# A change to a kernel

A Trainium2 kernel in raw Bass. Each change is traced through the code before it is run; then its result is given, and at the end why.

## The inputs

From the reference program:

~~~python
D_MODEL = 1024
BATCH = 1
SEQ = 256
DEPTH = 2
HEAD_DIM = 64
N_HEADS = D_MODEL // HEAD_DIM
H_DSA = N_HEADS // 2
H_FOX = N_HEADS - H_DSA
D_LATENT = D_MODEL // 8
H_IDX = 8
D_IDX = 64
TOPK_MAX = 256
Q_BLOCK = 128
D_FF = ((8 * D_MODEL // 3 + 127) // 128) * 128
N_BUCKETS = 32
MAX_DISTANCE = 128
EPS = 1e-6
NEG = -1e30
kernel_name = 'hybrid_dsa_fox_macaron'
_drawn_inputs = setup_inputs
def setup_inputs(seed: int = 0) -> dict:
    key = jax.random.key(seed)
    ks = jax.random.split(key, 20)
    in_width = H_DSA * HEAD_DIM + D_LATENT + H_IDX * D_IDX + D_IDX + H_IDX + 3 * H_FOX * HEAD_DIM + H_FOX
    f32 = jnp.float32
    def nrm(k, shape, fan_in):
        return jax.random.normal(k, shape, f32) * (fan_in ** -0.5)
    def gain(k, shape):
        return 1.0 + 0.05 * jax.random.normal(k, shape, f32)
    return {
        'x': jax.random.normal(ks[0], (BATCH, SEQ, D_MODEL), f32),
        'ffn1_norm': gain(ks[1], (DEPTH, D_MODEL)),
        'ffn1_gate': nrm(ks[2], (DEPTH, D_MODEL, D_FF), D_MODEL),
        'ffn1_up': nrm(ks[3], (DEPTH, D_MODEL, D_FF), D_MODEL),
        'ffn1_down': nrm(ks[4], (DEPTH, D_FF, D_MODEL), D_FF),
        'mix_norm': gain(ks[5], (DEPTH, D_MODEL)),
        'w_in': nrm(ks[6], (DEPTH, D_MODEL, in_width), D_MODEL),
        'b_forget': 2.0 + 3.0 * jax.random.uniform(ks[7], (DEPTH, H_FOX), f32),
        'ckv_norm': gain(ks[8], (DEPTH, D_LATENT)),
        'w_uk': nrm(ks[9], (DEPTH, D_LATENT, H_DSA, HEAD_DIM), D_LATENT),
        'w_uv': nrm(ks[10], (DEPTH, D_LATENT, H_DSA, HEAD_DIM), D_LATENT),
        'w_out': nrm(ks[11], (DEPTH, D_MODEL, D_MODEL), D_MODEL),
        'ffn2_norm': gain(ks[12], (DEPTH, D_MODEL)),
        'ffn2_gate': nrm(ks[13], (DEPTH, D_MODEL, D_FF), D_MODEL),
        'ffn2_up': nrm(ks[14], (DEPTH, D_MODEL, D_FF), D_MODEL),
        'ffn2_down': nrm(ks[15], (DEPTH, D_FF, D_MODEL), D_FF),
        'rel_bias': 0.5 * jax.random.normal(ks[16], (N_BUCKETS, H_DSA), f32),
        'final_norm': gain(ks[17], (D_MODEL,)),
    }
def setup_inputs(seed=0):
    import zlib
    import numpy as np
    out = dict(_drawn_inputs(seed))
    spreads = {}
    factors = {}
    for name, (base, spread) in spreads.items():
        noise = np.random.default_rng([zlib.crc32(name.encode()), seed]).standard_normal(out[name].shape)
        drawn = base * np.exp(spread * noise) if base else spread * noise
        out[name] = __import__('jax').numpy.asarray(drawn.astype(out[name].dtype))
    for name, factor in factors.items():
        out[name] = (out[name] * factor).astype(out[name].dtype)
    return out
~~~

## The kernel

This version passes the check below. Parts that the changes do not touch are left out, as marked.

~~~python
from contextlib import ExitStack
import numpy as np
import concourse.bass as bass
from concourse import mybir
F32 = mybir.dt.float32
F32R = mybir.dt.float32r
BF16 = mybir.dt.bfloat16
ALU = mybir.AluOpType
ACT = mybir.ActivationFunctionType
P = 128
D = 1024
S = 256
S3 = 3 * P
DEPTH = 2
NB = S // P
KT = D // P
HD = 64
NH = 8
TOPK = S // 4
DFF = ((8 * D // 3 + P - 1) // P) * P
NF = DFF // P
NBUCKET = 32
MAXDIST = 128
EPS = 1e-6
# ... lines 25 to 29 left out
UNIT = 1024
FRONT = 2 * UNIT
CHUNK = 3 * UNIT
MIXC = 12
LC = 2 * NF + MIXC
NCHUNK = DEPTH * LC
TAB = 384
TINY = 8
KW = HD + 2 * NH
MIX_USED = [(KT * (P + KW), TINY), (FRONT, UNIT), (FRONT, UNIT), (FRONT, UNIT), (FRONT, UNIT), (FRONT, UNIT),
            (FRONT, TINY), (FRONT, UNIT), (UNIT, TINY), (FRONT, UNIT), (FRONT, UNIT), (UNIT, UNIT)]
NEXT = [(MIX_USED[0], MIX_USED[1][0]), ((FRONT, UNIT), FRONT)] * (DEPTH - 1) + [(MIX_USED[0], MIX_USED[1][0]), ((0, 0), 0)]
KI, QI, KA, QA, FX = 0, 1, 5, 9, 13
NFEAT = 21
# ... lines 44 to 50 left out
C_CM = C_GN + DEPTH * NG
# ... lines 52 to 55 left out
def trunk(nc, x, stream, final_gain, consts, rel_bias, out, table):
    with ExitStack() as ctx:
        def sb(name, shape, dt=F32):
            return ctx.enter_context(nc.sbuf_tensor(name, shape, dt))
# ... lines 60 to 64 left out
        X = sb("X", [P, NB, D])
# ... lines 66 to 74 left out
        ms = sb("ms", [P, NB])
        rstd = sb("rstd", [P, NB])
        mhalf = sb("mhalf", [P, NB])
        fgain = sb("fgain", [P, D])
# ... lines 79 to 81 left out
        hhi = sb("hhi", [P, 2, S], F32R)
        hlo = sb("hlo", [P, 2, S], F32R)
# ... lines 84 to 87 left out
        feat = sb("feat", [P, NFEAT, S])
        xn = feat[:, NFEAT - 9:NFEAT - 1, :].rearrange("p a t -> p (a t)").rearrange("p (b d) -> p b d", b=NB)
        val = sb("val", [P, NB, D])
        gsum, usum, glo, ulo = (val[:, i // 2, i % 2 * 512:i % 2 * 512 + 512].rearrange("p (a t) -> p a t", a=2)
                                for i in range(4))
# ... lines 93 to 99 stand in the diff
        az = sb("az", [P, NB, NH])
        mz = sb("mz", [P, NB, NH])
        ez = sb("ez", [P, NB, NH])
        lz = sb("lz", [P, NB, NH])
        logf = sb("logf", [P, NB, NH])
        logf_hi = sb("logf_hi", [P, NB, NH], F32R)
# ... lines 106 to 129 left out
        gains_all = cst[:, C_GN:C_CM].rearrange("p (l g) -> p l g", l=DEPTH)
# ... lines 131 to 135 left out
        onehot_r = ohi[0:NBUCKET, 0:2, :].rearrange("p a t -> p (a t)")[:, 0:TAB]
        rbhi, rblo = (olo[0:NBUCKET, 0, i * NH:(i + 1) * NH] for i in range(2))
        tab = prT[0:NH, 0, :]
        ps = ctx.enter_context(nc.psum_tensor("ps", [P, 8, 512], F32))
        GU = 4
        ROWS_FFN, ROWS_MIX = 2, 7
# ... lines 142 to 150 stand in the diff
        tlo = [t[:, i, :] for t in (ur, ht) for i in range(2)]
        tsum = [val[:, i // 2, D // 2 + i % 2 * S:D // 2 + (i % 2 + 1) * S] for i in range(4)]
        front_in, back_in = sems("front_in0 front_in1"), sems("back_in0 back_in1")
        lead_in, x_in = sems("lead_in0 lead_in1 lead_in2"), sems("x_in0 x_in1")
        lead_hi, id_in = sems("lead_hi id_in")
        table_in, const_in, rb_in, fgain_in = sems("table_in const_in rb_in fgain_in")
        table_out, bias_in, out_done = sems("table_out bias_in out_done")
        half_set, nident_set, rb_set, tab_mm, tab_sb = sems(
            "half_set nident_set rb_set tab_mm tab_sb")
        hi_front, hi_back = sems("hi_front hi_back")
        w_front, w_back = sems("w_front w_back")
        front_done, back_done = sems("front_done back_done")
        x_ready, ss_out, ms_out, rstd_out, diag_out, rows_mm, rows_out = sems(
            "x_ready ss_out ms_out rstd_out diag_out rows_mm rows_out")
# ... lines 165 to 167 left out
        sig_out, hg_out, h_out, hhi_out, hlo_out, acc_mm = sems("sig_out hg_out h_out hhi_out hlo_out acc_mm")
        feat_mm, feat_out, ka_out, qi_out, wo_mm = sems("feat_mm feat_out ka_out qi_out wo_mm")
        tlo_out, tsum_out, scaled_out = sems("tlo_out tsum_out scaled_out")
        part_out, xg_out, fin_act = sems("part_out")[0], sems("xg_out0 xg_out1"), sems("fin_act")[0]
# ... lines 172 to 184 left out
        (fin_out,) = sems("fin_out")
# ... lines 186 to 193 left out
        def _(sp):
            sp.dma_start(X[:, 0, :], x[:, 0, :]).then_inc(x_in[0], 16)
            sp.dma_start(X[:, 1, :], x[:, 1, :]).then_inc(x_in[1], 16)
            for g, at in ((0, slice(0, 512)), (1, slice(512, UNIT)), (2, slice(UNIT, FRONT))):
                sp.dma_start(raw[:, 0, at], stream[0, :, at]).then_inc(lead_in[g], 16)
            def load_front(s, i):
                sp.dma_start(raw[:, s, 0:FRONT], stream[bass.ds(i * 2 + s, 1), :, 0:FRONT].rearrange(
                    "a p n -> (a p) n")).then_inc(front_in[s], 16)
            def load_back(s, i):
                sp.dma_start(raw[:, s, FRONT:CHUNK], stream[bass.ds(i * 2 + s, 1), :, FRONT:CHUNK].rearrange(
                    "a p n -> (a p) n")).then_inc(back_in[s], 16)
            def reload(i):
                for s in range(2):
                    sp.wait_ge(w_front, (i * 2 + s - 1) * 2)
                    load_front(s, i)
                    sp.wait_ge(w_back, i * 2 + s - 1)
                    load_back(s, i)
            load_front(1, 0)
            load_back(0, 0)
            load_back(1, 0)
            sp.dma_start(cst[:, C_CM:C_U], consts[:, C_CM:C_U]).then_inc(const_in, 16)
            sp.dma_start(tri_raw, consts[:, C_U:NC]).then_inc(tri_in, 16)
# ... lines 216 to 227 stand in the diff
            nc.gpsimd.memset(mhalf[:], -0.5).then_inc(half_set, 1)
            pool.wait_ge(half_set, 1)
            def power(n):
                for b in range(NB):
                    pool.wait_ge(ms_out, n * NB + b + 1)
                    nc.gpsimd.tensor_tensor(rstd[:, b:b + 1], ms[:, b:b + 1], mhalf[:, b:b + 1],
                                            ALU.pow).then_inc(rstd_out, 1)
            def split_front(l, m, half):
                k = NF + m
                s, at = k % 2, slice(half * UNIT, (half + 1) * UNIT)
# ... lines 238 to 241 left out
            def split_back(l, k):
                s, at = k % 2, slice(FRONT, CHUNK)
                if chunk(l, k):
                    pool.wait_ge(w_back, chunk(l, k))
                pool.wait_ge(hi_back, chunk(l, k) + 1)
                nc.gpsimd.tensor_tensor(wlo[:, s, at], raw[:, s, at], whi[:, s, at].bitcast(F32),
                                        ALU.subtract).then_inc(w_back, 1)
            def scale(l, t0, t1):
                for t in range(t0, t1):
                    pool.wait_ge(tsum_out, l * NWIDE + (t + 1))
                    nc.gpsimd.tensor_tensor(feat[:, QA + t, :], tsum[t % 4], rows[:, :], ALU.mult).then_inc(scaled_out, 1)
            def share(l, hh):
# ... lines 254 to 257 left out
                for b, at, m in ((0, slice(0, P), P), (1, slice(P, S3), S)):
                    t = nc.gpsimd.tensor_tensor(pr[:, s, at], pr[:, s, at], rinv[:, b, hh:hh + 1].to_broadcast([P, m]),
                                                ALU.mult)
# ... lines 261 to 263 left out
            nc.gpsimd.tensor_copy(rbhi, rb).then_inc(rb_set, 1)
            nc.gpsimd.tensor_copy(onehot_r, onehot).then_inc(rb_set, 1)
            pool.wait_ge(rb_set, 2)
            nc.gpsimd.tensor_tensor(rblo, rb, rbhi.bitcast(F32), ALU.subtract).then_inc(rb_set, 1)
            up = slice(UNIT, FRONT)
            pool.wait_ge(lead_in[2], 16)
            nc.gpsimd.tensor_copy(whi[:, 0, up], raw[:, 0, up]).then_inc(hi_front, 2)
            pool.wait_ge(hi_front, 2)
            pool.wait_ge(w_front, 1)
            nc.gpsimd.tensor_tensor(wlo[:, 0, up], raw[:, 0, up], whi[:, 0, up].bitcast(F32), ALU.subtract
# ... lines 274 to 282 stand in the diff
                power(l * 3 + 1)
                pool.wait_ge(cms_out, l + 1)
                nc.gpsimd.tensor_tensor(crstd[:, :], cms[:, :], mhalf[:, :], ALU.pow).then_inc(crstd_out, 1)
                split_front(l, 4, 0)
# ... lines 287 to 289 left out
                split_back(l, NF + 4)
# ... lines 291 to 295 left out
                for hh in range(2 * NH):
# ... lines 297 to 300 left out
                    if hh in (1, 3):
                        nc.gpsimd.tensor_tensor(decay[:, :, (hh - 1) * P:hh * P], decay[:, :, hh // 2 * P + P:hh // 2 * P + S],
                                                cmask[:, P:S].unsqueeze(1).to_broadcast([P, NH, P]), ALU.add
# ... lines 304 to 306 left out
            pool.wait_ge(x_ready, LAST * 2 * NB + 2)
            nc.gpsimd.tensor_tensor(xg[0], X[:, 0, 512:D], fgain[:, 512:D], ALU.mult).then_inc(xg_out[0], 1)
            power(LAST)
        @block.scalar
        def _(act):
            def split_front(l, k, i=0, used=FRONT):
                act.wait_ge(front_in[k % 2], front_arrivals(l, k, i))
                for at in (slice(0, used // 2), slice(used // 2, used)):
                    nc.scalar.copy(whi[:, k % 2, at], raw[:, k % 2, at]).then_inc(hi_front, 1)
            def split_back(l, k, i=0, used=UNIT):
                act.wait_ge(back_in[k % 2], arrivals(l, k, i))
                nc.scalar.copy(whi[:, k % 2, FRONT:FRONT + used],
                               raw[:, k % 2, FRONT:FRONT + used]).then_inc(hi_back, 1)
            def squares(n, b):
                act.wait_ge(x_ready, n * (2 * NB) + (2 * b + 2))
                nc.scalar.activation(xn[:, b, :], X[:, b, :], ACT.Square,
                                     accum_out=ss[:, b:b + 1]).then_inc(ss_out, 1)
            def norm(n, g, l, first=False):
# ... lines 325 to 327 left out
                for k in range(KT):
                    if k % 2 == 0:
                        act.wait_ge(xt_mm, n * (KT // 2) + (k // 2 + 1))
                    nc.scalar.mul(xhi[:, k, :], ps[:, 4 + k // 2, S * (k % 2):S * (k % 2) + S],
# ... lines 332 to 336 left out
            def ffn(l, phase):
                k0 = phase * (NF + MIXC)
                def step(f, i=0, back=UNIT, front=FRONT):
                    s, n = f % 2, l * (2 * NF) + i * 2 + (phase * NF + f)
                    bank = GU + 2 * s
                    if f > 0:
                        act.wait_ge(gate_mm, n + 1)
                        nc.scalar.copy(glo[:, s, :], ps[:, bank, S:2 * S]).then_inc(glo_out, 1)
                    act.wait_ge(hg_out, n + 1)
                    nc.scalar.activation(sig[:, s, :], hg[:, s, :], ACT.Sigmoid).then_inc(sig_out, 1)
                    if 0 < f < NF - 1:
                        act.wait_ge(front_done, n + 1)
                        nc.scalar.copy(ulo[:, s, :], ps[:, bank + 1, S:2 * S]).then_inc(ulo_out, 1)
                    act.wait_ge(h_out, n + 1)
                    nc.scalar.copy(hhi[:, s, :], hf[:, s, :]).then_inc(hhi_out, 1)
                    if back:
                        if f > 0:
                            act.wait_ge(back_done, n)
                        split_back(l, k0 + f + 1, i, back)
                    if front:
                        act.wait_ge(front_done, n + 1)
                        split_front(l, k0 + f + 2, i, front)
                if (l, phase) == (0, 0):
                    act.wait_ge(tab_mm, 1)
                    nc.scalar.mul(tab, ps[0:NH, TABB, 0:TAB], 1.0 / SCALE).then_inc(tab_sb, 1)
                    act.wait_ge(tab_sb, 1)
                    act.dma_start(table[:, 0:TAB], tab).then_inc(table_out, 16)
# ... lines 364 to 368 left out
                if (l, phase) == (0, 0):
                    act.wait_ge(table_out, 16)
                    act.dma_start(table[:, TAB:P * TAB].rearrange("h (p y) -> h p y", y=TAB),
                                  table[:, 0:TAB].unsqueeze(1).to_broadcast([NH, P - 1, TAB])).then_inc(table_out, 16)
                (front, back), after = NEXT[l * 2 + phase]
                step(NF - 2, front=front)
                step(NF - 1, back=back, front=after)
            def mix(l):
                def front(m):
                    split_front(l, NF + m, used=MIX_USED[m][0] if m < MIXC else FRONT)
                def back(m):
                    split_back(l, NF + m, used=MIX_USED[m][1] if m < MIXC else UNIT)
                def probs(hh):
# ... lines 382 to 385 left out
                    nc.scalar.activation(pr[:, t, 0:P], lg[:, t, 0:P], ACT.Exp, bias=nm[:, t, 0:1],
                                         scale=-1.0, accum_out=rsum[:, 0, hh:hh + 1])
                    nc.scalar.activation(pr[:, t, P:S3], lg[:, t, P:S3], ACT.Exp, bias=nm[:, t, 1:2],
                                         scale=-1.0, accum_out=rsum[:, 1, hh:hh + 1]).then_inc(pr_out, 1)
# ... lines 390 to 395 left out
                if l == 0:
                    act.wait_ge(table_out, 32)
                    skew = table[:, P - 1:P - 1 + P * (TAB - 1)].rearrange("h (p y) -> p h y", y=TAB - 1)
                    act.dma_start(bias[:, :, :], skew[:, :, 0:S]).then_inc(bias_in, 16)
                    act.dma_start(fgain[:, :], final_gain).then_inc(fgain_in, 16)
                back(1)
                act.wait_ge(ct_out, l + 1)
                nc.scalar.activation(csq, ct, ACT.Square).then_inc(csq_out, 1)
# ... lines 404 to 414 left out
                nc.scalar.mul(ncum, ps[0:NH, SUM, 0:S], -1.0 / SCALE).then_inc(ncum_out, 1)
# ... lines 416 to 419 left out
                nc.scalar.mul(chi[:, :], cn, gains_all[:, l, G_CKV:G_CKV + 1]).then_inc(chi_out, 1)
# ... lines 421 to 449 left out
                for b in range(NB):
                    nc.scalar.copy(val[:, b, 0:D // 2], ps[:, b, :]).then_inc(va_out, 1)
# ... lines 452 to 466 left out
                for p in range(NPAIR + 2):
# ... lines 468 to 484 left out
                    if p == 4:
                        act.wait_ge(vf_mm, l * 2 * 4 + 2 * 4)
                        for b in range(NB):
                            nc.scalar.mul(val[:, b, D // 2:D], ps[:, VALB + b, :], rstd[:, b:b + 1]).then_inc(vf_out, 1)
# ... lines 489 to 506 left out
            act.dma_start(onehot, consts[0:NBUCKET, C_OH:C_OH + TAB]).then_inc(table_in, 16)
# ... lines 508 to 510 left out
            for l in range(DEPTH):
                norm(l * 3, G_FFN1, l, first=l == 0)
                if l == 0:
                    split_back(l, 0)
                ffn(l, 0)
                norm(l * 3 + 1, G_MIX, l)
                mix(l)
# ... lines 518 to 534 stand in the diff
                nc.tensor.matmul(out_, a[0], b[0], start=start, stop=False)
                nc.tensor.matmul(out_, a[0], b[1], start=False, stop=False)
                return nc.tensor.matmul(out_, a[1], b[0], start=False, stop=stop)
            def wide(bank, a, k):
                nc.tensor.matmul(ps[:, bank, :], a[0], xboth[:, k, :], start=k == 0, stop=False)
                return nc.tensor.matmul(ps[:, bank, 0:S], a[1], xhi[:, k, :], start=False, stop=k == KT - 1)
            def first(pairs, n):
                for k in range(KT):
                    pe.wait_ge(xhi_out, n + k + 1)
                    for out_, a in pairs:
                        nc.tensor.matmul(out_, a(k)[0], xhi[:, k, :], start=k == 0, stop=False)
                        nc.tensor.matmul(out_, a(k)[1], xhi[:, k, :], start=False, stop=False)
                for k in range(KT):
                    pe.wait_ge(xlo_out, n + k + 1)
# ... lines 549 to 554 stand in the diff
            def lead(n):
                def lead_w(part, g, k):
                    return part[:, 0, g * UNIT + k * P:g * UNIT + (k + 1) * P]
                def gate_low(k):
                    nc.tensor.matmul(ps[:, 0, 0:S], lead_w(wlo, 0, k), xhi[:, k, :], start=False, stop=False)
                for k in range(KT):
                    if k % 4 == 0:
# ... lines 562 to 568 stand in the diff
                        gate_low(2 * k - KT)
                        gate_low(2 * k - KT + 1)
                gate_low(KT - 2)
                gate_low(KT - 1)
                pe.wait_ge(hi_front, 2)
                for k in range(KT):
                    nc.tensor.matmul(ps[:, 1, 0:S], lead_w(whi, 1, k), xhi[:, k, :], start=k == 0, stop=False)
                for k in range(KT):
                    pe.wait_ge(xlo_out, n + k + 1)
                    if k == KT - 2:
                        pe.wait_ge(w_front, 2)
                        for m in range(KT):
                            nc.tensor.matmul(ps[:, 1, 0:S], lead_w(wlo, 1, m), xhi[:, m, :], start=False, stop=False)
# ... lines 582 to 591 stand in the diff
                at = slice(0, S) if b is None else slice(b * P, (b + 1) * P)
                return xhi[:, k, at], xlo[:, k, at]
            def front_here(l, k, i=0, half=1):
                pe.wait_ge(w_front, chunk(l, k, i) * 2 + (half + 1))
            def back_here(l, k, i=0):
                pe.wait_ge(w_back, chunk(l, k, i) + 1)
            def norm(n):
                for b in range(NB):
                    for k in range(KT):
                        if k % 4 == 0:
                            pe.wait_ge(x_ready, n * (2 * NB) + (2 * b + k // 4 + 1))
                        t = nc.tensor.transpose(ps[:, 4 + k // 2, S * (k % 2) + b * P:S * (k % 2) + (b + 1) * P],
                                                X[:, b, k * P:(k + 1) * P], ident)
# ... lines 605 to 608 left out
            def spread(bank):
                for part in (diag_hi, diag_lo):
                    t = nc.tensor.matmul(ps[:, bank, 0:S], ones[:, :], part[:, :, :].rearrange("p b t -> p (b t)"),
                                         start=part is diag_hi, stop=part is diag_lo)
                return t
            def spread_rows(n, bank):
                pe.wait_ge(diag_out, n + 1)
                spread(bank).then_inc(rows_mm, 1)
            def ffn(l, phase):
                k0 = phase * (NF + MIXC)
                def up(f, i=0):
                    s, n = f % 2, l * (2 * NF) + i * 2 + (phase * NF + f)
                    if f == 0:
                        if (l, phase) == (0, 0):
# ... lines 623 to 629 stand in the diff
                                         l * (3 * KT) + 2 * phase * KT)
                        gate.then_inc(gate_mm, 1)
                        up.then_inc(front_done, 1)
                        return
                    for g in range(2):
                        if f >= 3:
                            if g == 0:
                                pe.wait_ge(gsum_out, l * (2 * NF - 2) + i * 2 + (phase * (NF - 1) + f - 2))
                            else:
                                pe.wait_ge(usum_out, l * (2 * NF - 4) + i * 2 + (phase * (NF - 2) + f - 2))
                        front_here(l, k0 + f, i, g)
                        for k in range(KT):
                            if f == 1 and g == 0 and k == KT // 2:
                                spread_rows(l * 3 + 2 * phase, ROWS_FFN)
                            if f == NF - 1 and g == 1:
                                t = three(ps[:, GU + 2 * s + 1, 0:S], w(s, UNIT + k * P, P), xt(k), k == 0, k == KT - 1)
# ... lines 646 to 648 left out
                def down(f, i=0):
                    s, n = f % 2, l * (2 * NF) + i * 2 + (phase * NF + f)
                    back_here(l, k0 + f, i)
                    pe.wait_ge(hlo_out, n + 1)
                    for b in range(NB):
                        h = (hhi[:, s, b * P:(b + 1) * P], hlo[:, s, b * P:(b + 1) * P])
                        for j in range(2):
                            t = three(ps[:, 2 * b + j, :], h, w(s, FRONT + j * 512, 512), f == 0, f == NF - 1)
# ... lines 657 to 662 stand in the diff
                    pe.wait_ge(tab_sb, 1)
                down(0)
                with pe.Fori(0, NF // 2 - 2) as i:
                    up(2, i)
                    down(1, i)
                    up(3, i)
                    down(2, i)
# ... lines 670 to 677 stand in the diff
                    return m % 2
                def back(m):
                    back_here(l, NF + m)
                    return m % 2
                def tile(j, s, at, midway=None, bank=GU):
                    if QI + 2 <= j < QA:
                        pe.wait_ge(qi_out, l * NQI + (j - 2))
                    elif j >= QA + NWIDE + 2:
                        pe.wait_ge(feat_out, l * NTILE + (j - QA - NWIDE))
                    elif j >= QA + NWIDE:
                        pe.wait_ge(tsum_out, l * NWIDE + (j - QA - 1))
                    for k in range(KT):
                        if midway and k == KT // 2:
                            midway()
                        t = three(ps[:, bank + j % 2, 0:S], w(s, at + k * P, P), xt(k), k == 0, k == KT - 1)
                    t.then_inc(feat_mm, 1)
                def wide_tile(t, s, at):
                    if t < 2:
                        pe.wait_ge(ka_out, l * (QA - KA) + (t + 3))
                    elif t < 4:
# ... lines 698 to 703 left out
                def value(u, b, s, at):
                    for kk in range(2):
                        t = three(ps[:, VALB + b, :], xt(2 * u + kk, b), w(s, at + kk * 512, 512),
                                  2 * u + kk == 0, 2 * u + kk == KT - 1)
                    t.then_inc(vf_mm, 1)
                def project(k, b, s, at):
                    a = ohi[:, k, b * P:(b + 1) * P], olo[:, k, b * P:(b + 1) * P]
                    for j in range(2):
                        t = three(ps[:, 2 * b + j, :], a, w(s, at + j * 512, 512), k == 0, k == KT - 1)
                        if k == KT - 1 and j == 0:
                            t.then_inc(acc_mm, 1)
                    t.then_inc(wo_mm, 1)
                def logits(p):
# ... lines 717 to 722 left out
                    elif g:
# ... lines 724 to 727 left out
                    for i in range(2):
                        rows = slice(HD * i, HD * i + HD)
                        nc.tensor.matmul(ps[:, LOGB + i, 0:P], feat[rows, q, 0:P], feat[rows, key, 0:P],
                                         start=g == 1, stop=True, skip_group_check=True)
                    for i in range(2):
                        rows = slice(HD * i, HD * i + HD)
                        nc.tensor.matmul(ps[:, LOGB + i, P:S3], feat[rows, q, P:S], feat[rows, key, :],
                                         start=g == 1, stop=True, skip_group_check=True).then_inc(qk_mm, 1)
# ... lines 736 to 742 left out
                def attend(p):
# ... lines 744 to 748 left out
                    for i in range(2):
                        v = slice((2 * p + i) * HD, (2 * p + i + 1) * HD)
                        nc.tensor.matmul(ps[i * HD:(i + 1) * HD, PVB, 0:S], val[:, 0, v], prT[:, i, 0:S],
                                         start=True, stop=False)
                    for i in range(2):
                        v = slice((2 * p + i) * HD, (2 * p + i + 1) * HD)
# ... lines 755 to 778 left out
                tile(QI + 2, back(1), FRONT)
                pe.wait_ge(tri_set, 1)
                pe.wait_ge(logf_lo_out, l + 1)
                for b in range(NB):
                    for part in (logf_hi, logf_lo):
                        t = nc.tensor.matmul(ps[0:NH, SUM, b * P:S], part[:, b, :], tri[:, b, b * P:S],
                                             start=(b, part is logf_hi) == (0, True), stop=(b, part is logf_lo) == (1, True))
# ... lines 786 to 788 left out
                def index(h2, bank):
# ... lines 790 to 792 left out
                    for i in range(2):
                        rows = slice(HD * i, HD * i + HD)
                        nc.tensor.matmul(ps[:, bank + i, 0:P], feat[rows, QI + h2, 0:P], feat[rows, KI, 0:P],
# ... lines 796 to 922 left out
            for l in range(DEPTH):
# ... lines 924 to 930 left out
        def _(dve):
            def split_front(l, k, i=0, used=FRONT, halves=(0, 1)):
                for half in halves:
                    s, at = k % 2, slice(half * (used // 2), (half + 1) * (used // 2))
# ... lines 935 to 937 left out
            def split_back(l, k, i=0, used=UNIT):
                s, at = k % 2, slice(FRONT, FRONT + used)
                dve.wait_ge(hi_back, chunk(l, k, i) + 1)
                nc.vector.tensor_tensor(wlo[:, s, at], raw[:, s, at], whi[:, s, at].bitcast(F32),
                                        ALU.subtract).then_inc(w_back, 1)
# ... lines 943 to 945 left out
            def mean(n, b):
                dve.wait_ge(ss_out, n * NB + b + 1)
                nc.vector.tensor_scalar(ms[:, b:b + 1], ss[:, b:b + 1], 1.0 / D, EPS, ALU.mult, ALU.add
                                        ).then_inc(ms_out, 1)
            def diagonal_low(r):
                for b in range(NB):
                    t = nc.vector.scalar_tensor_tensor(out=diag_lo[:, b, :], in0=ident, scalar=r[:, b:b + 1],
                                                       in1=diag_hi[:, b, :].bitcast(F32), op0=ALU.mult, op1=ALU.subtract)
                return t
            def norm(n, g, l, k, bank, first=False):
                if first:
                    for i in range(2):
                        at = slice(i * 512, (i + 1) * 512)
# ... lines 959 to 963 left out
                for t in range(KT):
                    if t % 2 == 0:
                        dve.wait_ge(xhi_out, n * KT + (t + 2))
                    nc.vector.scalar_tensor_tensor(
                        out=xlo[:, t, :], in0=ps[:, 4 + t // 2, S * (t % 2):S * (t % 2) + S],
                        scalar=gains_all[:, l, g + t:g + t + 1], in1=xhi[:, t, :].bitcast(F32),
                        op0=ALU.mult, op1=ALU.subtract).then_inc(xlo_out, 1)
# ... lines 971 to 977 left out
                for b in range(NB):
                    dve.wait_ge(rstd_out, n * NB + b + 1)
                    t = nc.vector.tensor_scalar(diag_hi[:, b, :], ident, rstd[:, b:b + 1], None, ALU.mult)
                t.then_inc(diag_hi_out, 1)
                dve.wait_ge(diag_hi_out, n + 1)
                diagonal_low(rstd).then_inc(diag_out, 1)
                split_front(l, k, halves=(1,))
                dve.wait_ge(rows_mm, n + 1)
                nc.vector.tensor_copy(rows[:, :], ps[:, bank, 0:S]).then_inc(rows_out, 1)
                dve.wait_ge(rows_out, n + 1)
            def residual(b, j, factor):
                at = slice(j * 512, (j + 1) * 512)
                nc.vector.scalar_tensor_tensor(out=X[:, b, at], in0=ps[:, 2 * b + j, :], scalar=factor,
                                               in1=X[:, b, at], op0=ALU.mult, op1=ALU.add).then_inc(x_ready, 1)
            def ffn(l, phase):
                k0 = phase * (NF + MIXC)
                def step(f, i=0, back=UNIT, front=FRONT):
                    s, n = f % 2, l * (2 * NF) + i * 2 + (phase * NF + f)
                    dve.wait_ge(gate_mm, n + 1)
                    if f == 0:
                        nc.vector.tensor_tensor(hg[:, s, :], ps[:, 0, 0:S], rows[:, :], ALU.mult).then_inc(hg_out, 1)
                    else:
                        m, bank = l * (2 * NF - 2) + i * 2 + (phase * (NF - 1) + f), GU + 2 * s
                        dve.wait_ge(glo_out, m)
                        nc.vector.tensor_tensor(gsum[:, s, :], ps[:, bank, 0:S], glo[:, s, :], ALU.add).then_inc(gsum_out, 1)
                        dve.wait_ge(gsum_out, m)
                        nc.vector.tensor_tensor(hg[:, s, :], gsum[:, s, :], rows[:, :], ALU.mult).then_inc(hg_out, 1)
                    dve.wait_ge(hg_out, n + 1)
                    nc.vector.tensor_tensor(ur[:, s, :], hg[:, s, :], rows[:, :], ALU.mult).then_inc(ur_out, 1)
                    dve.wait_ge(sig_out, n + 1)
                    dve.wait_ge(ur_out, n + 1)
                    nc.vector.tensor_tensor(ht[:, s, :], ur[:, s, :], sig[:, s, :], ALU.mult).then_inc(ht_out, 1)
# ... lines 1010 to 1012 left out
                    else:
                        u = l * (2 * NF - 4) + i * 2 + (phase * (NF - 2) + f)
                        dve.wait_ge(ulo_out, u)
                        nc.vector.tensor_tensor(usum[:, s, :], ps[:, bank + 1, 0:S], ulo[:, s, :], ALU.add
# ... lines 1017 to 1020 left out
                    nc.vector.tensor_tensor(hf[:, s, :], ht[:, s, :], up, ALU.mult).then_inc(h_out, 1)
                    dve.wait_ge(hhi_out, n + 1)
                    nc.vector.tensor_tensor(hlo[:, s, :], hf[:, s, :], hhi[:, s, :].bitcast(F32), ALU.subtract
                                            ).then_inc(hlo_out, 1)
                    if (f, phase) == (0, 0):
                        dve.wait_ge(w_back, chunk(l, 0) + 1)
                    if back:
                        split_back(l, k0 + f + 1, i, back)
                    if front:
                        split_front(l, k0 + f + 2, i, front)
                step(0)
                step(1)
                with dve.Fori(0, NF // 2 - 2) as i:
                    step(2, i)
                    step(3, i)
# ... lines 1036 to 1041 stand in the diff
                dve.wait_ge(back_done, l * (2 * NF) + (phase + 1) * NF)
                residual(1, 1, 0.5)
            def mix(l):
                def front(m, halves=(0, 1)):
                    split_front(l, NF + m, used=MIX_USED[m][0] if m < MIXC else FRONT, halves=halves)
                def back(m):
                    split_back(l, NF + m, used=MIX_USED[m][1] if m < MIXC else UNIT)
                def take(r0, r1):
                    ats = slice(0, P), slice(P, S3)
                    for r in range(r0, r1):
                        n = l * (2 * NB * (TOPK // 8)) + 2 * NB * r
                        for b in range(NB):
                            if r:
                                wait_apart(top_step, n - NB + (b + 1), b)
                            elif b == 0:
# ... lines 1057 to 1062 left out
                def maxima(hh):
                    g, h = divmod(hh, NH)
                    s, bank = hh % 4, LOGB + hh % 2
# ... lines 1066 to 1068 left out
                    for b, at, n in ((0, slice(0, P), P), (1, slice(P, S3), S)):
                        add = bias[:, h, S - n:S] if g == 0 else decay[:, h, at]
                        t = nc.vector.tensor_tensor_reduce(lg[:, s, at], ps[:, bank, at], add, -SCALE, -LOWEST,
                                                           ALU.add, ALU.min, nm[:, s, b:b + 1])
# ... lines 1073 to 1080 left out
                def tile_out(j, bank=GU):
                    dve.wait_ge(feat_mm, l * NFEAT + j + 1)
                    nc.vector.tensor_tensor(feat[:, j, :], ps[:, bank + j % 2, 0:S], rows[:, :], ALU.mult
                                            ).then_inc(feat_out, 1)
                def tile_sum(t):
# ... lines 1086 to 1088 left out
                    nc.vector.tensor_tensor(tsum[t % 4], ps[:, TILEB[t % 4], 0:S], tlo[t % 4], ALU.add
# ... lines 1090 to 1092 left out
                nc.vector.tensor_tensor(ct, ps[:, CB, 0:S], rows[:, :], ALU.mult).then_inc(ct_out, 1)
                dve.wait_ge(feat_mm, l * NFEAT + KI + 1)
                nc.vector.tensor_copy(wft, ps[0:KW, KIB, 0:S]).then_inc(wft_out, 1)
                for half in (slice(0, HD), slice(HD, P)):
                    t = nc.vector.tensor_tensor(feat[half, KI, :], ps[0:HD, KIB, 0:S], rows[0:HD, :], ALU.mult)
# ... lines 1098 to 1100 left out
                for b in range(NB):
                    at = b * 2 * NH
                    nc.vector.tensor_scalar(wf[:, b, :], ps[:, WFB, at:at + NH], rstd[:, b:b + 1],
                                            rstd[:, b:b + 1], ALU.mult, ALU.mult)
                    t = nc.vector.scalar_tensor_tensor(out=zf[:, b, :], in0=ps[:, WFB, at + NH:at + 2 * NH],
                                                       scalar=rstd[:, b:b + 1], in1=gains_all[:, l, G_BF:G_BF + NH],
                                                       op0=ALU.mult, op1=ALU.add)
# ... lines 1108 to 1110 left out
                nc.vector.scalar_tensor_tensor(out=az[:], in0=zf[:], scalar=-1.0, in1=zf[:], op0=ALU.mult,
                                               op1=ALU.max).then_inc(az_out, 1)
                dve.wait_ge(css_mm, l + 1)
                nc.vector.tensor_scalar(cms[:, :], ps[:, CB, 0:NB], 1.0 / P, EPS, ALU.mult, ALU.add).then_inc(cms_out, 1)
# ... lines 1115 to 1123 left out
                for b in range(NB):
                    t = nc.vector.tensor_scalar(diag_hi[:, b, :], ident, crstd[:, b:b + 1], None, ALU.mult)
# ... lines 1126 to 1130 left out
                nc.vector.tensor_tensor(cn, ct, ps[:, CB, 0:S], ALU.mult).then_inc(cn_out, 1)
                dve.wait_ge(chi_out, l + 1)
                nc.vector.scalar_tensor_tensor(out=clo[:], in0=cn, scalar=gains_all[:, l, G_CKV:G_CKV + 1],
                                               in1=chi[:].bitcast(F32), op0=ALU.mult, op1=ALU.subtract
                                               ).then_inc(clo_out, 1)
                front(3)
                for h in range(NH):
# ... lines 1138 to 1140 left out
                    for b, at, n in ((0, slice(0, P), P), (1, slice(P, S3), S)):
                        t = nc.vector.scalar_tensor_tensor(
                            out=score[:, at], in0=relu[:, h % 4, at], scalar=wf[:, b, h:h + 1],
                            in1=score[:, at] if h else cmask[:, S - n:S], op0=ALU.mult, op1=ALU.add)
# ... lines 1145 to 1211 left out
                dve.wait_ge(acc_mm, l * 8 + 4)
# ... lines 1213 to 1215 left out
                dve.wait_ge(acc_mm, l * 8 + 5)
# ... lines 1217 to 1222 left out
            nc.vector.tensor_scalar(nident[:], ident, NEG, None, ALU.mult).then_inc(nident_set, 1)
            for b in range(NB):
                dve.wait_ge(x_in[b], 16)
                nc.vector.memset(spare[:, b:b + 1], 0.0).then_inc(x_ready, 2)
            for l in range(DEPTH):
                norm(l * 3, G_FFN1, l, 1, ROWS_FFN, first=l == 0)
                ffn(l, 0)
                norm(l * 3 + 1, G_MIX, l, NF + 1, ROWS_MIX)
                mix(l)
# ... lines 1232 to 1259 stand in the diff
        return dist
    ratio = MAXDIST // exact
    steps = sum(dist ** exact >= exact ** exact * ratio ** k for k in range(1, exact + 1))
    return min(exact + steps, NBUCKET - 1)
def shape_constants():
    c = np.zeros((P, NC + TAB), np.float32)
# ... lines 1266 to 1271 left out
    for y in range(TAB):
# ... lines 1273 to 1277 left out
def lay_out(a):
    f = np.float32
    stream = np.zeros((DEPTH, LC, P, CHUNK), f)
    for name, at in (("ffn1", 0), ("ffn2", NF + MIXC)):
        stream[:, at:at + NF, :, 0:UNIT] = by_k(a[name + "_gate"], P)
        stream[:, at:at + NF, :, UNIT:FRONT] = by_k(a[name + "_up"], P)
        stream[:, at:at + NF, :, FRONT:] = a[name + "_down"].reshape(DEPTH, NF, P, D)
    w = a["w_in"]
    hw = NH * HD
    at = np.cumsum([0, hw, P, NH * HD, HD, NH, hw, hw, hw, NH])
# ... lines 1288 to 1290 left out
    wo = a["w_out"].reshape(DEPTH, KT, P, D)
    place = {
        0: [np.concatenate([by_k(c, P)[:, 0], by_k(np.concatenate([ki, wi, fl], 2), KW)[:, 0]], 2)],
        1: [qi[:, 0], qi[:, 1], qi[:, 2]],
        2: [qi[:, 3], np.concatenate([a["w_uk"].reshape(DEPTH, P, hw), a["w_uv"].reshape(DEPTH, P, hw)], 2), qa[:, 0]],
# ... lines 1296 to 1305 left out
    for m, parts in place.items():
        for i, part in enumerate(parts):
            if part is not None:
                stream[:, NF + m, :, i * UNIT:i * UNIT + part.shape[2]] = part
    gains = np.zeros((P, DEPTH, NG), f)
    for name, col in (("ffn1_norm", G_FFN1), ("mix_norm", G_MIX), ("ffn2_norm", G_FFN2)):
        gains[:, :, col:col + KT] = a[name].reshape(DEPTH, KT, P).transpose(2, 0, 1)
# ... lines 1313 to 1316 left out
    return {
        "x": np.ascontiguousarray(a["x"].reshape(NB, P, D).transpose(1, 0, 2)),
        "stream": stream.reshape(NCHUNK, P, CHUNK),
        "final_gain": np.ascontiguousarray(np.broadcast_to(a["final_norm"][None], (P, D))),
# ... lines 1321 to 1323 left out
def kernel(**inputs):
# ... lines 1325 to 1329 left out
    out = nc.dram_tensor("out", (NB, P, D), F32, kind="ExternalOutput").ap()
    table = nc.dram_tensor("table", (NH, P * TAB), F32, kind="Internal").ap()
    trunk(nc, *args, out, table)
    r = run_bass_kernel_spmd(nc, [arrays], core_ids=[0])
    return r.results[0]["out"].reshape(1, S, D)
~~~

## The check

Each version is built for the chip and then run in the instruction-level simulator with its race detector on. The run must end, and the outputs must be finite and agree with the reference within bounds. A version can fail by a data race, a semaphore race, a deadlock, NaN or inf, wrong values, a read of memory that it has not written, or a refusal by the build. The simulator fills memory that was never written with NaN and refuses most reads of bytes that still belong to an earlier tile.

## Change 1, to the kernel above

~~~diff
--- before.py
+++ after.py
@@ -93,7 +93,7 @@
         wft = decay[0:KW, 1, 0:S]
         ncum = decay[0:NH, 2, 0:S]
         xg = [val[:, b, 512:D] for b in range(NB)]
-        ssh = sb("ssh", [P, NB, 2])
+        ssh = sb("ssh", [P, 2 * NB])
         part = sb("part", [P, NB])
         wf = sb("wf", [P, NB, NH])
         zf = sb("zf", [P, NB, NH])
@@ -142,9 +142,10 @@
         CB = 2
         KIB = 0
         TABB = 3
-        WARMB = 3
+        WARMB = 2
         WFB = 3
         SUM = 1
+        LAST_PIECES = [(b, slice(j * 512, (j + 1) * 512)) for b in range(NB) for j in range(2)]
         LOGB, TURNB, PVB, FILLB, VALB = 6, 5, 4, 2, 0
         NPAIR = NH
         TILEB = 5, 4, 3, 2
@@ -216,12 +217,13 @@
             reload(1)
             with sp.Fori(2, NCHUNK // 2) as i:
                 reload(i)
+            sp.wait_ge(fin_out, 1)
+            sp.dma_start(out[0, :, 0:512], xn[:, 0, 0:512]).then_inc(out_done, 16)
             sp.wait_ge(fin_act, 1)
-            sp.wait_ge(fin_out, 1)
-            sp.dma_start(out[0, :, :], xn[:, 0, :]).then_inc(out_done, 16)
+            sp.dma_start(out[0, :, 512:D], xn[:, 0, 512:D]).then_inc(out_done, 16)
             sp.wait_ge(fin_out, 2)
-            sp.dma_start(out[1, :, 0:512], xn[:, 1, 0:512]).then_inc(out_done, 16)
-            sp.wait_ge(out_done, 16 * 3)
+            sp.dma_start(out[1, :, 512:D], xn[:, 1, 512:D]).then_inc(out_done, 16)
+            sp.wait_ge(out_done, 16 * 4)
         @block.gpsimd
         def _(pool):
             nc.gpsimd.memset(mone[:], -1.0)
@@ -274,9 +276,12 @@
                                     ).then_inc(w_front, 1)
             LAST = DEPTH * 3
             for l in range(DEPTH):
+                if l:
+                    split_back(l, 0)
                 power(l * 3)
-                pool.wait_ge(diag_out, l * 3 + 1)
-                split_back(l, 0)
+                if l == 0:
+                    pool.wait_ge(diag_out, l * 3 + 1)
+                    split_back(l, 0)
                 if l == 0:
                     pool.wait_ge(tri_in, 16)
                     nc.gpsimd.tensor_copy(tri[:, :, :].rearrange("p b t -> p (b t)"), tri_raw).then_inc(tri_set, 1)
@@ -518,17 +523,15 @@
                 norm(l * 3 + 2, G_FFN2, l)
                 ffn(l, 1)
             n = DEPTH * 3
-            for b in range(NB):
-                for j in range(2):
-                    at = slice(j * 512, (j + 1) * 512)
-                    act.wait_ge(x_ready, n * 2 * NB + (2 * b + j + 1))
-                    nc.scalar.activation(xn[:, b, at], X[:, b, at], ACT.Square, accum_out=ssh[:, b, j:j + 1]).then_inc(ss_out, 1)
-            for b in range(NB):
+            for i, (b, at) in enumerate(LAST_PIECES):
+                act.wait_ge(x_ready, n * 2 * NB + (i + 1))
+                nc.scalar.activation(xn[:, b, at], X[:, b, at], ACT.Square, accum_out=ssh[:, i:i + 1]).then_inc(ss_out, 1)
+            for b, at in ((0, slice(512, D)), (1, slice(0, 512))):
                 act.wait_ge(xg_out[b], 1)
                 act.wait_ge(rstd_out, n * NB + b + 1)
-                nc.scalar.mul(xn[:, b, 512:D], xg[b], rstd[:, b:b + 1]).then_inc(fin_act, 1)
+                nc.scalar.mul(xn[:, b, at], xg[b], rstd[:, b:b + 1]).then_inc(fin_act, 1)
             act.wait_ge(fin_act, 2)
-            act.dma_start(out[1, :, 512:D], xn[:, 1, 512:D]).then_inc(out_done, 16)
+            act.dma_start(out[1, :, 0:512], xn[:, 1, 0:512]).then_inc(out_done, 16)
         @block.tensor
         def _(pe):
             def three(out_, a, b, start, stop):
@@ -549,6 +552,10 @@
                     last = [nc.tensor.matmul(out_, a(k)[0], xlo[:, k, :], start=False, stop=k == KT - 1)
                             for out_, a in pairs]
                 return last
+            def relative_bias():
+                pe.wait_ge(rb_set, 3)
+                nc.tensor.matmul(ps[0:NH, TABB, 0:TAB], rbhi, onehot_r, start=True, stop=False)
+                nc.tensor.matmul(ps[0:NH, TABB, 0:TAB], rblo, onehot_r, start=False, stop=True).then_inc(tab_mm, 1)
             def idle(n):
                 for _ in range(n):
                     nc.tensor.matmul(ps[:, WARMB, 0:S], chi[:, 0:P], chi[:, :], start=True, stop=True)
@@ -562,7 +569,9 @@
                         pe.wait_ge(lead_hi, k // 4 + 1)
                     pe.wait_ge(xhi_out, n + k + 1)
                     nc.tensor.matmul(ps[:, 0, 0:S], lead_w(whi, 0, k), xhi[:, k, :], start=k == 0, stop=False)
-                    if k < KT // 2:
+                    if k == KT // 2 - 1:
+                        relative_bias()
+                    elif k < KT // 2:
                         idle(1)
                     elif k < KT - 1:
                         pe.wait_ge(w_front, 1)
@@ -582,10 +591,6 @@
                     last = [nc.tensor.matmul(ps[:, g, 0:S], lead_w(whi, g, k), xlo[:, k, :], start=False, stop=k == KT - 1)
                             for g in range(2)]
                 return last
-            def relative_bias():
-                pe.wait_ge(rb_set, 3)
-                nc.tensor.matmul(ps[0:NH, TABB, 0:TAB], rbhi, onehot_r, start=True, stop=False)
-                nc.tensor.matmul(ps[0:NH, TABB, 0:TAB], rblo, onehot_r, start=False, stop=True).then_inc(tab_mm, 1)
             def w(s, at, n):
                 return whi[:, s, at:at + n], wlo[:, s, at:at + n]
             def xt(k, b=None):
@@ -623,7 +628,6 @@
                             gate, up = lead(0)
                             gate.then_inc(gate_mm, 1)
                             up.then_inc(front_done, 1)
-                            relative_bias()
                             return
                         front_here(l, k0)
                         gate, up = first([(ps[:, g, 0:S], lambda k, g=g: w(0, g * UNIT + k * P, P)) for g in range(2)],
@@ -657,6 +661,24 @@
                             if f == NF - 1 and (b, j) != (1, 1):
                                 t.then_inc(acc_mm, 1)
                     t.then_inc(back_done, 1)
+                def piece(f, b, j):
+                    s, at = f % 2, slice(b * P, (b + 1) * P)
+                    return three(ps[:, 2 * b + j, :], (hhi[:, s, at], hlo[:, s, at]), w(s, FRONT + j * 512, 512),
+                                 False, f == NF - 1)
+                def last_downs():
+                    n, f = l * (2 * NF) + (phase * NF + NF), NF - 1
+                    back_here(l, k0 + NF - 2)
+                    pe.wait_ge(hlo_out, n - 1)
+                    piece(f - 1, 0, 0)
+                    piece(f - 1, 0, 1)
+                    back_here(l, k0 + f)
+                    pe.wait_ge(hlo_out, n)
+                    for j in range(2):
+                        piece(f, 0, j).then_inc(acc_mm, 1)
+                    piece(f - 1, 1, 0)
+                    piece(f, 1, 0).then_inc(acc_mm, 1)
+                    piece(f - 1, 1, 1).then_inc(back_done, 1)
+                    piece(f, 1, 1).then_inc(back_done, 1)
                 up(0)
                 up(1)
                 if (l, phase) == (0, 0):
@@ -670,8 +692,11 @@
                 up(NF - 2)
                 down(NF - 3)
                 up(NF - 1)
-                down(NF - 2)
-                down(NF - 1)
+                if (l, phase) == (DEPTH - 1, 1):
+                    last_downs()
+                else:
+                    down(NF - 2)
+                    down(NF - 1)
             def mix(l):
                 def front(m, half=1):
                     front_here(l, NF + m, 0, half)
@@ -1036,6 +1061,8 @@
                 (front, back), after = NEXT[l * 2 + phase]
                 step(NF - 2, front=front)
                 step(NF - 1, back=back if phase == 0 else 0, front=0)
+                if (l, phase) == (DEPTH - 1, 1):
+                    return
                 for b, j in ((0, 0), (0, 1), (1, 0)):
                     dve.wait_ge(acc_mm, l * 8 + 5 * phase + (2 * b + j + 1))
                     residual(b, j, 0.5)
@@ -1232,28 +1259,40 @@
                 norm(l * 3 + 2, G_FFN2, l, NF + MIXC + 1, ROWS_FFN)
                 ffn(l, 1)
             n = DEPTH * 3
-            def first_half(b):
+            def last_residual(i):
+                b, at = LAST_PIECES[i]
+                if i < 3:
+                    dve.wait_ge(acc_mm, (DEPTH - 1) * 8 + 5 + (i + 1))
+                else:
+                    dve.wait_ge(back_done, DEPTH * 2 * NF)
+                nc.vector.scalar_tensor_tensor(out=X[:, b, at], in0=ps[:, i, :],
+                                               scalar=0.5, in1=X[:, b, at], op0=ALU.mult, op1=ALU.add).then_inc(x_ready, 1)
+            def mean_first(b):
                 dve.wait_ge(ss_out, n * NB + 2 * b + 1)
-                nc.vector.tensor_scalar(part[:, b:b + 1], ssh[:, b, 0:1], 1.0 / D, EPS, ALU.mult, ALU.add
+                nc.vector.tensor_scalar(part[:, b:b + 1], ssh[:, 2 * b:2 * b + 1], 1.0 / D, EPS, ALU.mult, ALU.add
                                         ).then_inc(part_out, 1)
-            def whole(b):
+            def mean_add(b):
                 dve.wait_ge(ss_out, n * NB + 2 * b + 2)
                 dve.wait_ge(part_out, b + 1)
-                nc.vector.scalar_tensor_tensor(out=ms[:, b:b + 1], in0=ssh[:, b, 1:2], scalar=1.0 / D,
+                nc.vector.scalar_tensor_tensor(out=ms[:, b:b + 1], in0=ssh[:, 2 * b + 1:2 * b + 2], scalar=1.0 / D,
                                                in1=part[:, b:b + 1], op0=ALU.mult, op1=ALU.add).then_inc(ms_out, 1)
-            def close(b):
+            def close(b, at):
                 dve.wait_ge(rstd_out, n * NB + b + 1)
-                nc.vector.scalar_tensor_tensor(out=xn[:, b, 0:512], in0=X[:, b, 0:512], scalar=rstd[:, b:b + 1],
-                                               in1=fgain[:, 0:512], op0=ALU.mult, op1=ALU.mult).then_inc(fin_out, 1)
-            first_half(0)
-            whole(0)
-            first_half(1)
+                nc.vector.scalar_tensor_tensor(out=xn[:, b, at], in0=X[:, b, at], scalar=rstd[:, b:b + 1],
+                                               in1=fgain[:, at], op0=ALU.mult, op1=ALU.mult).then_inc(fin_out, 1)
+            last_residual(0)
+            last_residual(1)
+            mean_first(0)
+            last_residual(2)
+            mean_add(0)
+            last_residual(3)
             dve.wait_ge(fgain_in, 16)
-            dve.wait_ge(x_ready, n * 2 * NB + 2 * NB)
-            nc.vector.tensor_tensor(xg[1], X[:, 1, 512:D], fgain[:, 512:D], ALU.mult).then_inc(xg_out[1], 1)
-            whole(1)
-            close(0)
-            close(1)
+            dve.wait_ge(x_ready, n * 2 * NB + 4)
+            close(0, slice(0, 512))
+            mean_first(1)
+            mean_add(1)
+            nc.vector.tensor_tensor(xg[1], X[:, 1, 0:512], fgain[:, 0:512], ALU.mult).then_inc(xg_out[1], 1)
+            close(1, slice(512, D))
 def bucket(dist):
     dist, exact = max(dist, 0), NBUCKET // 2
     if dist < exact:
~~~

### Trace

1. Diff in order.
 - `ssh` goes from [P, NB, 2] to [P, 4].
 - `WARMB` goes from 3 to 2, and `LAST_PIECES` is new.
 - SP stores four output halves and waits for `out_done` 64.
 - Pool, for l = 1, runs `split_back(l, 0)` before `power(3)` and drops its `diag_out` wait.
 - ACT squares by piece, then scales (0, upper) and (1, lower).
 - PE moves `relative_bias` into `lead` at k = 3.
 - PE's very last two downs become `last_downs`.
 - DVE returns early from the last `ffn`, then runs `last_residual`, `mean_first`, `mean_add` and `close` with new slices.

2. `ssh` columns. i = 0..3 maps to (0,lo), (0,hi), (1,lo), (1,hi). `mean_first(b)` reads column 2b and `mean_add(b)` reads 2b+1, so b = 1 reads columns 2 and 3. All four are written by `accum_out=ssh[:, i:i + 1]` before the matching `ss_out`. Baseline n*NB = 12: the waits are 13 and 14 for b = 0, 15 and 16 for b = 1, which are the numbers of the increments that write those columns.

3. Bank 2 for `idle`. Could the warm matmul destroy live data? In `lead` it now runs at k = 0, 1, 2, into bank 2. The next printed PE writer of bank 2 is `spread_rows(..., ROWS_FFN)` in `up(1)`, whose first matmul has start on. Matmuls complete in program order, and DVE reads bank 2 only after `rows_mm`. Transposes use banks 4 to 7, the lead uses 0 and 1. `down(0)` starts bank 2 afresh later. Other calls of `idle` are in omitted lines and cannot be judged. In `lead`, the split of banks is what makes the moved table matmul safe: had idle stayed on bank 3, the k < 3 calls would still precede it.

4. `relative_bias` at k = 3. It waits `rb_set` 3. Can Pool reach 3 without PE? Its printed order is memsets, the half_set wait, two copies, the wait for 2, then `rblo` with the third increment; all of it stands before the `lead_in[2]` work and before `power(0)`. The input DMA `onehot` is issued by ACT before its norm; the waits at 261 to 263 are omitted. No printed wait goes back to PE.
 The table matmuls go to bank 3 rows 0..7, start on the first. The open gate group is in bank 0, so its written bits survive.
 `k == 3` takes the first arm, k = 0..2 idle, k = 4..6 take `w_front`. At k = 4, 5, 6, gate_low gets (0,1), (2,3), (4,5), and the tail gives 6 and 7: unchanged.

5. Earlier `tab_mm`. ACT reads bank 3 perhaps while PE still fills banks 0 and 1: different banks. PE's next write to bank 3 is `down(0)`, behind `pe.wait_ge(tab_sb, 1)`. The write of `tab` in `prT` comes earlier than before; its earliest point is still after ACT's own norm and after `rb_set` 3. No printed reader of `prT` is active then. `relative_bias` is now defined before `lead`, so the name resolves.

6. Pool's move at l = 1. NF = 22, LC = 56, chunk(1,0) = 56. The waits are `w_back` 56 and `hi_back` 57.
 - `hi_back` 57 comes from ACT `ffn(0, 1)` `step(NF-1)` with back = UNIT from NEXT[1], chunk 22+12+21+1 = 56. It does not need `power(3)`, so there is no cycle.
 - `w_back` 56 comes from DVE `step(NF-2)`, chunk 55.
 - WAR on `wlo` slot 0: its last reader is the down of chunk 54, f = 20. ACT waited `back_done` n = 43 before its copy, and down index 42 makes 43. The slot is free.
 - Could DVE increment `w_back` first? Its next one is in layer 1 `step(0)`, behind `dve.wait_ge(w_back, chunk(l, 0) + 1)`.
 - SP's reload of chunk 58 waits `w_back` 57, hence after Pool's and ACT's reads of `raw` slot 0.
 
7. What did the dropped `diag_out` 4 wait protect? Pool's next rstd write is `power(4)`, waiting `ms_out` 9. DVE issues that mean after waiting `rows_mm` 4, which PE raised after `diag_out` 4. The rstd readers for the diagonal are therefore done.

8. `last_downs`: l = 1, phase 1, n = 88, f = 21.
 - f-1 = 20 uses slot 0, `hlo_out` 87; f = 21 uses slot 1, `hlo_out` 88. Per bank the order is 20 then 21, start False, stop only at 21. All four banks get both.
 - `acc_mm`: 8 (layer 0) + 5 = 13 before, then 14, 15, 16 for banks 0, 1, 2. `back_done`: 86 before, then 87 and 88 on bank 3's pieces.
 - Does anything wait `back_done` 87 before `hlo_out` 88? ACT `step(21)` has back = 0 by NEXT[3], so its `if back` block is skipped. ACT `step(20)` waits 86, given by the down of f = 19; the same wait frees `hhi` slot 1. DVE `step(21)` has back 0 and front 0. No cycle appears.
 - `wlo`/`whi` slot 0 back stays intact, since no chunk 112 is split.

9. `last_residual(i)`: 14, 15, 16 for i < 3, else 88. It reads `ps[:, i, :]`, which is 2b+j. PE has finished each bank when its semaphore rises; the next PE writes go to other banks, so no collision. `x_ready` goes 25 to 28, and the early return in DVE `ffn` prevents doubled residuals.

10. DVE interleave. `mean_first(0)` needs ss 13, from x_ready 25. `mean_add(0)` needs ss 14, from x_ready 26, issued by then. Pool needs x_ready 26, writes `xg[0]`, then `ms_out` 13 gives `rstd_out` 13. `close(0)` waits 13, after x_ready 28 and `fgain_in`. Then ss 15 and 16, `ms_out` 14, `xg[1]`, `rstd_out` 14, `close(1)`. ACT's squares are issued before its rstd waits. Nothing circular. Same-engine reads of `part` and X have waits `part_out` and x_ready; `xg[1]` reads X[:,1,0:512], covered by the 28 wait.

11. Is `xn` scratch overwritten safely? Square 0 writes (0,lo); `close(0)` writes it after rstd 13, which follows ss 14. Square 3 writes (1,hi); `close(1)` follows ss 16. ACT's muls target (0,hi) and (1,lo), after rstd 13 and 14. `xg[1]` occupies val[:,1,512:], the old `ulo`, whose DVE reads precede the last residuals; its contents are X[:,1,0:512] times fgain[:,0:512], matching the destination slice.

12. Stores. fin_out 1 stores (0,lo), fin_act 1 stores (0,hi), fin_out 2 stores (1,hi), and ACT's own DMA after fin_act 2 stores (1,lo). Each half goes once; 4 × 16 = 64 equals the final wait. `close` increments follow DVE order and `fin_act` follows ACT order, both strict FIFO by the Trainium skill's page on TensorE.

13. Weighing. No fault is found in the printed lines. The riskiest new access is Pool's early write of `wlo` slot 0, closed by ACT's `back_done` 43 wait behind `hi_back` 57; next is the bank 2 warm matmul, whose omitted callers leave some doubt. The forecast is a pass.

Verdict before the run: it passes the check (chance of passing: 88 in 100).

### Result

The version passed the check.

## Why change 1 passed

A near version failed with a data race:

~~~text
PsumBankConflict: PSUM bank conflict (core 0): DVE READ(ps) and the earlier PE WRITE(ps) both use PSUM bank 3, partitions 0-31, and nothing orders them: the earlier instruction is PE instruction #5457 and engine DVE is only synchronized with PE instructions through #5454.
Prior Instruction I-4683 :  PE Matmult out=[dt.float32@ps_set+1792:[[4096, 128], [1, 256]]] in=[dt.float32r@whi_set+5888:[[6144, 128], [1, 256]], dt.float32r@hlo_set+384:[[512, 128], [1, 128]]] start_tensor_calc=False stop_tensor_calc=True tile_size=(128, 128) tile_position=(0, 0)  update:S[back_done]++1
[cut]
~~~

From that version to this one (the hunks that bear on the fault; 3 others are left out):

~~~diff
--- before.py
+++ after.py
@@ -146,6 +146,5 @@
         WFB = 3
         SUM = 1
-        LAST_PIECES = [(b, slice(j * 512, (j + 1) * 512)) for b, j in ((0, 0), (0, 1), (1, 0))] + [
-            (1, slice(512, 768)), (1, slice(768, D))]
+        LAST_PIECES = [(b, slice(j * 512, (j + 1) * 512)) for b in range(NB) for j in range(2)]
         LOGB, TURNB, PVB, FILLB, VALB = 6, 5, 4, 2, 0
         NPAIR = NH
@@ -663,12 +662,8 @@
                                 t.then_inc(acc_mm, 1)
                     t.then_inc(back_done, 1)
-                def piece(f, b, j, c0=0, c1=512):
+                def piece(f, b, j):
                     s, at = f % 2, slice(b * P, (b + 1) * P)
-                    out_, (whole, low) = ps[:, 2 * b + j, c0:c1], w(s, FRONT + j * 512 + c0, c1 - c0)
-                    high, open_ = hhi[:, s, at], c1 - c0 < 512
-                    nc.tensor.matmul(out_, high, whole, start=False, stop=False, skip_group_check=open_)
-                    nc.tensor.matmul(out_, high, low, start=False, stop=False, skip_group_check=open_)
-                    return nc.tensor.matmul(out_, hlo[:, s, at], whole, start=False, stop=f == NF - 1,
-                                            skip_group_check=open_)
+                    return three(ps[:, 2 * b + j, :], (hhi[:, s, at], hlo[:, s, at]), w(s, FRONT + j * 512, 512),
+                                 False, f == NF - 1)
                 def last_downs():
                     n, f = l * (2 * NF) + (phase * NF + NF), NF - 1
@@ -684,6 +679,5 @@
                     piece(f, 1, 0).then_inc(acc_mm, 1)
                     piece(f - 1, 1, 1).then_inc(back_done, 1)
-                    piece(f, 1, 1, 0, 256).then_inc(acc_mm, 1)
-                    piece(f, 1, 1, 256, 512).then_inc(back_done, 1)
+                    piece(f, 1, 1).then_inc(back_done, 1)
                 up(0)
                 up(1)
@@ -1268,10 +1262,9 @@
             def last_residual(i):
                 b, at = LAST_PIECES[i]
-                if i < 4:
+                if i < 3:
                     dve.wait_ge(acc_mm, (DEPTH - 1) * 8 + 5 + (i + 1))
                 else:
                     dve.wait_ge(back_done, DEPTH * 2 * NF)
-                bank = 2 * b + at.start // 512
-                nc.vector.scalar_tensor_tensor(out=X[:, b, at], in0=ps[:, bank, at.start % 512:(at.stop - 1) % 512 + 1],
+                nc.vector.scalar_tensor_tensor(out=X[:, b, at], in0=ps[:, i, :],
                                                scalar=0.5, in1=X[:, b, at], op0=ALU.mult, op1=ALU.add).then_inc(x_ready, 1)
             def mean_first(b):
~~~

The riskiest spot is DVE reading a down-projection bank while PE is still finishing the others. `last_residual(i)` reads `ps[:, i, :]`. For i < 3 it waits `acc_mm` 14, 15 or 16, each raised by that bank's last matmul. Bank 3 is read only after `dve.wait_ge(back_done, DEPTH * 2 * NF)`, which is 88, raised by the single `piece(f, 1, 1)` over all 512 columns. PE writes none of these banks after its own increment.

The near version cut that piece in two. `piece(f, 1, 1, 0, 256)` raised `acc_mm` to 17 and released the residual of columns 0 to 255. PE then issued three more matmuls for columns 256 to 511, still in bank 3. The message fits: the write is at `ps_set+1792`, which is 3 × 512 + 256, it updates `back_done`, and it is #5457 while DVE is ordered only through #5454, three matmuls earlier. The columns are disjoint, but the rule, in the message and on the Trainium skill's PSUM page, goes by bank and quadrant, and on trn2 such an overlap raises `PSUM_COLLISION`. The whole-bank piece followed by the `back_done` wait removes the overlap. The near version was not run on a chip.

The trace in hindsight. The forecast was right. Steps 8 and 9 decided it: `back_done` 88 comes from the last bank 3 matmul, `acc_mm` 14 to 16 from the last matmuls of banks 0 to 2, and the next PE writes go elsewhere. Step 1 is false in "SP stores four output halves": SP stores three and ACT stores (1, 0:512); step 12 has it right. Step 3 is false in "the split of banks is what makes the moved table matmul safe": the `idle` calls in `lead` at k = 0 to 2 all come before `relative_bias()` and none follows it there, so within `lead` bank 3 would have served too, as the same sentence goes on to say. The recounts of 56, 57, 43, 86, 87, 88 and x_ready 25 to 28 hold. Step 3 left open the unseen callers of `idle` on bank 2, and step 4 the left-out Pool lines; the result settles both for the simulator.

To carry over. When a last accumulation is split so that a reader can start sooner, check that PE has no write left in the same PSUM bank and quadrant after the increment the reader waits on; disjoint columns of one bank do not make it safe.
